# A change to a kernel

A Trainium2 kernel in raw Bass. Each change is traced through the code before it is run; then its result is given, and at the end why.

## The inputs

From the reference program:

~~~python
D_MODEL = 2048
BATCH = 1
SEQ = 512
DEPTH = 1
CHUNK = 64
EPS = 1e-6
SSM_WIDTH = D_MODEL // 4
SSM_GROUP = 16
SSM_GROUPS = SSM_WIDTH // SSM_GROUP
SSM_STATE = 64
MLSTM_WIDTH = D_MODEL - SSM_WIDTH
MLSTM_HEADS = 4
MLSTM_HEAD_DIM = MLSTM_WIDTH // MLSTM_HEADS
CONV_WIDTH = 4
PEER_HEADS = 8
PEER_QUERY_DIM = 256
PEER_NKEYS = 128
PEER_TOPK = 16
PEER_EXPERTS = PEER_NKEYS * PEER_NKEYS
PEER_TOKEN_BLOCK = 128
IN_SPLITS = (SSM_WIDTH, MLSTM_WIDTH, MLSTM_WIDTH, MLSTM_HEADS, MLSTM_HEADS, D_MODEL, D_MODEL)
IN_WIDTH = sum(IN_SPLITS)
IN_OFFSETS = tuple(int(o) for o in np.cumsum(IN_SPLITS)[:-1])
kernel_name = 'hybrid_s5_mlstm_peer_block'
~~~

The reference program's inputs, by name, type and shape:

~~~text
x: float32 [1, 512, 2048]
norm1_g: float32 [1, 2048]
w_in: float32 [1, 2048, 7688]
lam_re: float32 [1, 32, 64]
lam_im: float32 [1, 32, 64]
log_dt: float32 [1, 32]
b_re: float32 [1, 32, 64, 16]
b_im: float32 [1, 32, 64, 16]
c_re: float32 [1, 32, 16, 64]
c_im: float32 [1, 32, 16, 64]
d_skip: float32 [1, 512]
w_glu: float32 [1, 512, 4096]
conv_w: float32 [1, 4, 1536]
conv_b: float32 [1, 1536]
w_q: float32 [1, 4, 384, 384]
w_k: float32 [1, 4, 384, 384]
w_v: float32 [1, 4, 384, 384]
b_i: float32 [1, 4]
b_f: float32 [1, 4]
mh_gain: float32 [1, 1536]
mlstm_skip: float32 [1, 1536]
w_mlstm_out: float32 [1, 1536, 2048]
w_out: float32 [1, 2048, 2048]
norm2_g: float32 [1, 2048]
w_query: float32 [1, 2048, 2048]
key1: float32 [1, 8, 128, 128]
key2: float32 [1, 8, 128, 128]
expert_u: float32 [1, 16384, 2048]
expert_v: float32 [1, 16384, 2048]
norm_f_g: float32 [2048]
~~~

## The kernel

This version passes the check below. Parts that the changes do not touch are left out, as marked.

~~~python
from contextlib import ExitStack
import numpy as np
import concourse.bass as bass
from concourse import mybir
ALU = mybir.AluOpType
ACT = mybir.ActivationFunctionType
AX_X = mybir.AxisListType.X
F32 = mybir.dt.float32
F32R = mybir.dt.float32r
I32 = mybir.dt.int32
U32 = mybir.dt.uint32
P = 128
T = 512
D = 2048
KC = D // P
SSM_W, ML_W, HEADS, HD = 512, 1536, 4, 384
SC, MC, HC = SSM_W // P, ML_W // P, HD // P
TB = T // P
STATE, GROUP, GROUPS = 64, 16, 32
PH, NKEY, TOPK = 8, 128, 16
EPS = 1e-6
UNIT = 2048
U_SSM, U_XM, U_Z, U_GA, U_GB = 0, 4, 16, 28, 44
U_GLU, U_QKV, U_YB, U_WO = 60, 68, 76, 92
U_HEAD = 108
U_FILL = U_HEAD + 6 * PH
U_GATE = U_FILL + 4
U_LAST = U_GATE + 32
U_DOWN = U_LAST + 4
GROUPS_E = 32
N_FILL, N_GATE, N_LAST = 4 * PH, 4 * PH + 4, 4 * PH + 36
EARLY = (N_LAST + 4) // 4
U_PAIR = U_DOWN + 4 * (EARLY - 1)
N_STREAM = U_PAIR + 8 * (GROUPS_E - EARLY) + 4
O_GLU, O_QKV, O_YB, O_WO, O_UP = 60, 92, 132, 148, 164
V_G1, V_G2, V_GF, V_DSKIP, V_CW, V_CB, V_GAIN, V_SKIP = 0, 16, 32, 48, 52, 100, 112, 124
V_LRE, V_LIM, V_LDT, V_BI, V_BF, N_VEC = 136, 152, 168, 184, 185, 186
LOG2E, LN2_HI, LN2_LO = 1.4426950408889634, 0.693359375, -2.12194440e-4
ROUND = 12582912.0
HALF_PI = (1.5703125, 4.837512969970703125e-4, 7.54978995489188216e-8)
NEG_BIG = -3.0e38
S5_STEPS, ML_STEPS, PK_STEPS, PICK_STEPS = 164, 27, 67, 64
def build(nc, a, out_d):
    ctx = ExitStack()
    with ctx:
        base = (nc.sbuf_base + 63) // 64 * 64
        room = nc.sbuf_usable_end - base
        def S(name, shape, dt, kb):
            size = 4 * int(np.prod(shape[1:]))
            assert kb * 1024 + size <= room, (name, kb * 1024 + size, room)
            return nc.alloc_sbuf_tensor_at(name, shape, dt, offset=base + int(kb * 1024))
        def sem(name):
            return ctx.enter_context(nc.semaphore(name))
# ... lines 54 to 101 left out
        k_lo = S("k_lo", [P, HC, T], F32R, 114)
        v_hi = S("v_hi", [P, TB, HD], F32R, 120)
        v_lo = S("v_lo", [P, TB, HD], F32R, 126)
        p_hi = S("p_hi", [P, TB, T], F32R, 132)
        p_lo = S("p_lo", [P, TB, T], F32R, 140)
# ... lines 107 to 115 left out
        ex = S("ex", [P, 2, T], F32, 188)
        hh = S("hh", [P, HC, T], F32, 192)
        rd = S("rd", [P, T], F32, 198)
        gcol = S("gcol", [P, TB], F32, 200)
        mg_hi = S("mg_hi", [P, KC, T], F32R, 96)
# ... lines 121 to 133 left out
        tw = S("tw", [P, 256], F32, 196)
        v12 = S("v12", [P, 2, TB, TOPK], F32, 197)
        i12u = S("i12u", [P, 2, TB, TOPK], U32, 197.5)
        i12 = S("i12", [P, 2, TB, TOPK], F32, 198)
        cand = S("cand", [P, TB, TOPK, TOPK], F32, 88)
        eq = S("eq", [P, TB * TOPK, TOPK], F32, 92)
        tv = S("tv", [P, TB, TOPK], F32, 198.5)
        pos = S("pos", [P, TB, TOPK], U32, 198.75)
        ab_u = S("ab_u", [P, 2, TB, TOPK], U32, 199)
        ab = S("ab", [P, 2, TB, TOPK], F32, 199.5)
        ge = S("ge", [P, TB, TOPK], F32, 200)
        gz = S("gz", [P, 2, TB], F32, 200.25)
        slot = S("slot", [P, 3, TB, PH, TOPK], F32, 176)
        sgl = S("sgl", [P, 2, T], F32, 192)
        slot_t = S("slot_t", [P, 2, T], F32, 82)
        gate_hi = S("gate_hi", [P, T], F32R, 80)
        gate_lo = S("gate_lo", [P, T], F32, 86)
        hot_i = S("hot_i", [P, 2, 8, P], F32R, 48)
        hot_j = S("hot_j", [P, 2, 8, P], F32, 56)
        hot_jh = S("hot_jh", [P, 2, 8, P], F32R, 64)
        hot_jl = S("hot_jl", [P, 2, 8, P], F32R, 72)
        gst = S("gst", [P, 2, P, 32], F32, 160)
        gl = S("gl", [P, 2, T], F32, 196)
        gg = S("gg", [P, 2, 16, P], F32, 80)
        act_hi = S("act_hi", [P, 2, 4, T], F32R, 160)
        act_lo = S("act_lo", [P, 2, 4, T], F32R, 176)
        fin = S("fin", [P, 2, T], F32, 96)
        def bank(name):
            return ctx.enter_context(nc.psum_tensor(name, [P, T], F32))
        mm = [bank("mm0"), bank("mm1")]
        sb_ = [bank("sc0"), bank("sc1")]
        dn, st = bank("dn"), bank("st")
        pv = [bank("pv0"), bank("pv1")]
        vo = [pv[0], pv[1], sb_[0], sb_[1]]
        hsq = (ex[:, 0, :], ex[:, 1, :], pf[:, 0, :])
        eqs = (eq[:], cand[:].rearrange("p b k a -> p (b k) a"))
        spill = nc.dram_tensor("spill", (56, P, T), F32).ap()
        ya_d = nc.dram_tensor("ya_d", (KC, P, T), F32).ap()
        gates_d = nc.dram_tensor("gates_d", (3, HEADS, T), F32).ap()
        h2_d = nc.dram_tensor("h2_d", (P, KC, T), F32).ap()
        up_d = nc.dram_tensor("up_d", (4 * EARLY, P, T), F32).ap()
        g_d = nc.dram_tensor("g_d", (16, P, P, 32), F32).ap()
        raw_in = [sem("raw_in0"), sem("raw_in1")]
        hi_done, lo_done = sem("hi_done"), sem("lo_done")
        proj_done, proj_free = sem("proj_done"), sem("proj_free")
        vec_in, x_in = sem("vec_in"), [sem(f"x_in{i}") for i in range(4)]
        wif_in, craw_in = sem("wif_in"), sem("craw_in")
        const_done, onesr_done = sem("const_done"), sem("onesr_done")
        sq_done, ssq_done, rt_done, rs_done = sem("sq_done"), sem("ssq_done"), sem("rt_done"), sem("rs_done")
        xn_done, ahi_done, alo_done = sem("xn_done"), sem("ahi_done"), sem("alo_done")
        stage_out = [sem("stage_out0"), sem("stage_out1")]
        if_done, ge_sem, gates_done, gates_out = sem("if_done"), sem("ge_sem"), sem("gates_done"), sem("gates_out")
        coef_done, chunk_done, bc_in = sem("coef_done"), sem("chunk_done"), sem("bc_in")
        bu_done, bus_done, tab_done, rot_done = sem("bu_done"), sem("bus_done"), sem("tab_done"), sem("rot_done")
        prot_done, scan_done, out_r_done, out_i_done = sem("prot_done"), sem("scan_done"), sem("out_r_done"), sem("out_i_done")
        cm_done, yp_done, yg_done, yhi_done, ylo_done = sem("cm_done"), sem("yp_done"), sem("yg_done"), sem("yhi_done"), sem("ylo_done")
        sg_done, ya_done = sem("sg_done"), sem("ya_done")
        sa_in, ya_out = [sem("sa_in0"), sem("sa_in1")], [sem("ya_out0"), sem("ya_out1")]
        xm_in, sz_in, bcst_in = sem("xm_in"), sem("sz_in"), sem("bcst_in")
        cv_done, silu_done, xchi_done, xclo_done = sem("cv_done"), sem("silu_done"), sem("xchi_done"), sem("xclo_done")
        xmhi_done, xmlo_done = sem("xmhi_done"), sem("xmlo_done")
        qkv_hi_done = sem("qkv_hi_done")
        s_done, en_done, ex_done = sem("s_done"), sem("en_done"), sem("ex_done")
        pf_done, phi_done, plo_done = sem("pf_done"), sem("phi_done"), sem("plo_done")
        den_done, pv_done, pv_free, hz_done = sem("den_done"), sem("pv_done"), sem("pv_free"), sem("hz_done")
        mu_done, hc_done, hsq_done, var_done = sem("mu_done"), sem("hc_done"), sem("hsq_done"), sem("var_done")
        std_done, xs_done, hf_done, hfhi_done, hflo_done = sem("std_done"), sem("xs_done"), sem("hf_done"), sem("hfhi_done"), sem("hflo_done")
        yl_in = [sem("yl_in0"), sem("yl_in1")]
# ... lines 202 to 223 left out
        def _(sp):
            for i in range(4):
                sp.dma_start(x[:, 4 * i:4 * i + 4, :], a["xT"][:, 4 * i:4 * i + 4, :]).then_inc(x_in[i], 16)
            for k in range(2):
                sp.dma_start(raw[:, k, :], a["stream"][k]).then_inc(raw_in[k], 16)
            with sp.Fori(1, N_STREAM // 2) as m:
                for k in range(2):
                    sp.wait_ge(hi_done, 2 * m + k - 1)
                    sp.wait_ge(lo_done, 2 * m + k - 1)
                    sp.dma_start(raw[:, k, :], a["stream"][2 * m + k]).then_inc(raw_in[k], 16)
        @block.gpsimd
        def _(pool):
            n = [0]
            def step(ins):
                n[0] += 1
                ins.then_inc(pool_step, 1)
                pool.wait_ge(pool_step, n[0])
# ... lines 241 to 293 left out
            def conv_lo(h, c):
                pool.wait_ge(xchi_done, 3 * h + c + 1)
                pool.tensor_tensor(xc_lo[:, 3 * h + c, :], xcf[:, c % 2, :],
                                   xc_hi[:, 3 * h + c, :].bitcast(F32), ALU.subtract).then_inc(xclo_done, 1)
            for c in range(HC):
                conv_lo(0, c)
            def glu_block(p, b):
                pool.wait_ge(proj_free, O_GLU + 4 * p + 2 * b + 2)
                pool.wait_ge(sa_in[b], 16 * p + 16)
                pool.tensor_tensor(vt[:, b, :], vt[:, b, :], sa[:, b, :], ALU.mult).then_inc(ya_done, 1)
                pool.wait_ge(ya_done, 2 * p + b + 1)
                pool.dma_start(ya_d[2 * p + b], vt[:, b, :]).then_inc(ya_out[b], 16)
# ... lines 306 to 313 left out
            def z_gate(h):
                pool.wait_ge(sz_in, 16 * h + 16)
                for c in range(HC):
                    pool.wait_ge(pv_free, 3 * h + c + 1)
                    pool.tensor_tensor(hh[:, c, :], hh[:, c, :], sz[:, c, :], ALU.mult).then_inc(hz_done, 1)
            def skips(h):
                for c in range(HC):
                    if c >= 2:
                        pool.wait_ge(hf_done, 3 * h + c - 1)
                    pool.tensor_tensor(xcf[:, c % 2, :], xc_hi[:, 3 * h + c, :].bitcast(F32),
                                       xc_lo[:, 3 * h + c, :].bitcast(F32), ALU.add).then_inc(xs_done, 1)
            def key_unit_lo(h):
                m = U_QKV // 2 + h
                pool.wait_ge(lo_done, 2 * m + 1)
                pool.wait_ge(hi_done, 2 * m + 2)
                pool.tensor_tensor(wlo[:, 1, :], raw[:, 1, :], whi[:, 1, :].bitcast(F32), ALU.subtract)\
                    .then_inc(lo_done, 1)
            def xm_low(h):
                for c in range(HC):
                    pool.wait_ge(xmhi_done, 3 * h + c + 1)
                    pool.tensor_tensor(xm_lo[:, c, :], xmr[:, c, :], xm_hi[:, c, :].bitcast(F32), ALU.subtract)\
                        .then_inc(xmlo_done, 1)
            def head(h, first, last):
# ... lines 337 to 342 left out
                pool.wait_ge(en_done, 4 * h)
                pool.wait_ge(pv_free, 3 * h)
                pool.dma_start(m_bc[:], gates_d[1, h].partition_broadcast(P)).then_inc(bcst_in, 16)
                pool.dma_start(em_bc[:], gates_d[2, h].partition_broadcast(P)).then_inc(bcst_in, 16)
# ... lines 347 to 353 left out
                if not first:
                    pool.wait_ge(xclo_done, 3 * h + (3 if last else 6))
                    skips(h - 1)
                if not last:
# ... lines 358 to 387 left out
            def next_lo(m, k):
                nm, nk = (m, 1) if k == 0 else (m + 1, 0)
                pool.wait_ge(hi_done, 2 * nm + nk + 1)
                pool.tensor_tensor(wlo[:, nk, :], raw[:, nk, :], whi[:, nk, :].bitcast(F32), ALU.subtract)\
                    .then_inc(lo_done, 1)
            def indices(hd):
                for r in range(2):
                    pool.wait_ge(eq_done, 2 * hd + r + 1)
                    for tb in range(TB):
                        e = eqs[r][:, tb * TOPK:(tb + 1) * TOPK, :]
                        last = pool.tensor_tensor(
                            e, e, i12[:, r, tb, :].unsqueeze(1).to_broadcast([P, TOPK, TOPK]), ALU.mult)
                    last.then_inc(eqm_done, 1)
            def head_lo(hd, units):
                for n in units:
                    next_lo(U_HEAD // 2 + 3 * hd + n // 2, n % 2)
# ... lines 404 to 414 left out
            def hot_low(n, b):
                pool.wait_ge(hotj_done, n + 1)
                pool.tensor_tensor(hot_jl[:, b, :, :], hot_j[:, b, :, :],
                                   lo_cols[:, n, :].unsqueeze(2).to_broadcast([P, 8, P]), ALU.mult)\
                    .then_inc(hotl_done, 1)
# ... lines 420 to 459 left out
        def _(act):
            def met():
                act.wait_ge(const_done, 4)
            def split_hi(m, k, free=None):
                act.wait_ge(raw_in[k], 16 * m + 16)
                if free is not None:
                    act.wait_ge(*free)
                act.activation(whi[:, k, :], raw[:, k, :], ACT.Copy).then_inc(hi_done, 1)
            def next_hi(m, k, free):
                nm, nk = (m, 1) if k == 0 else (m + 1, 0)
                split_hi(nm, nk, free)
            def squares(r, src):
                for d in range(KC):
                    if 16 * r + d >= 2:
                        act.wait_ge(ssq_done, 16 * r + d - 1)
                    if r == 0 and d % 4 == 0:
                        act.wait_ge(x_in[d // 4], 16)
                    act.activation(sq[:, d % 2, :], src[:, d, :], ACT.Square).then_inc(sq_done, 1)
                act.wait_ge(ms_done, r + 1)
                act.activation(rs[:], ms[:], ACT.Sqrt).then_inc(rt_done, 1)
# ... lines 480 to 491 left out
            def spilled(m, k, func):
                next_hi(m, k, (proj_done, 2 * m + k))
                act.wait_ge(proj_done, 2 * m + k + 1)
                act.wait_ge(stage_out[k], 16 * (m - U_XM // 2))
                act.activation(stage[:, k, :], mm[k][:], func).then_inc(proj_free, 1)
                act.wait_ge(proj_free, 2 * m + k + 1)
                act.dma_start(spill[2 * m + k - U_XM], stage[:, k, :]).then_inc(stage_out[k], 16)
# ... lines 499 to 526 left out
            def conv_high(h, c):
                act.wait_ge(cv_done, 3 * h + c + 1)
                if c == 2:
                    act.wait_ge(xclo_done, 3 * h + 1)
                act.activation(xcf[:, c % 2, :], cv[:, c % 2, :], ACT.Silu).then_inc(silu_done, 1)
                met()
                act.wait_ge(silu_done, 3 * h + c + 1)
                act.activation(xc_hi[:, 3 * h + c, :], xcf[:, c % 2, :], ACT.Copy).then_inc(xchi_done, 1)
# ... lines 535 to 540 left out
            with act.Fori(0, 4) as q:
                for k in range(2):
                    next_hi(U_GLU // 2 + q, k, (proj_done, O_GLU + 8 * q + 4 * k))
                    for b in range(2):
                        act.wait_ge(proj_done, O_GLU + 8 * q + 4 * k + 2 * b + 2)
                        act.wait_ge(proj_free, O_GLU + 8 * q + 4 * k + 2 * b - 2)
                        act.activation(sgt[:, b, :], (mm, pv)[b][1][:], ACT.Sigmoid).then_inc(sg_done, 1)
            def xm_high(h):
                act.wait_ge(xm_in, 16 * h + 16)
                for c in range(HC):
                    act.activation(xm_hi[:, c, :], xmr[:, c, :], ACT.Copy).then_inc(xmhi_done, 1)
            def tail_squares(h):
                for c in range(HC):
                    act.wait_ge(hc_done, 3 * h + c + 1)
                    act.activation(hsq[c], hh[:, c, :], ACT.Square).then_inc(hsq_done, 1)
            def tail_root(h):
                act.wait_ge(msd_done, h + 1)
                act.activation(rs[:], cv[:, 0, :], ACT.Sqrt).then_inc(std_done, 1)
            def tail_high(h):
                for c in range(HC):
                    met()
                    act.wait_ge(hf_done, 3 * h + c + 1)
                    act.activation(xc_hi[:, 3 * h + c, :], hh[:, c, :], ACT.Copy).then_inc(hfhi_done, 1)
            def head(h, first, last):
                def qkv(j):
                    act.wait_ge(proj_done, O_QKV + 10 * h + j + 1)
                    src, scale = mm[j % 2][:], HD ** -0.5 if 3 <= j < 6 else 1.0
                    dst = q_hi[:, j, :] if j < 3 else k_hi[:, j - 3, :] if j < 6 else v_hi[:, j - 6, :]
                    act.activation(dst, src if j < 6 else src[:, 0:HD], ACT.Copy, scale=scale).then_inc(qkv_hi_done, 1)
                def weights(s):
                    act.wait_ge(en_done, 4 * h + s + 1)
                    act.activation(ex[:, s % 2, 0:T - P * s], ex[:, s % 2, 0:T - P * s], ACT.Exp).then_inc(ex_done, 1)
                def weighted_high(s):
                    act.wait_ge(pf_done, 4 * h + s + 1)
                    act.activation(p_hi[:, s, P * s:T], pf[:, s % 2, 0:T - P * s], ACT.Copy).then_inc(phi_done, 1)
# ... lines 576 to 638 left out
            def stored_up(half, k):
                n = 2 * half + k
                act.wait_ge(proj_done, O_UP + n + 1)
                act.wait_ge(up_out[k], 16 * half)
                act.activation(sgl[:, k, :], mm[k][:], ACT.Gelu_apprx_tanh).then_inc(proj_free, 1)
                act.wait_ge(proj_free, O_UP + n + 1)
                act.dma_start(up_d[n], sgl[:, k, :]).then_inc(up_out[k], 16)
            def queries(hd):
                m = U_HEAD // 2 + 3 * hd
                for k in range(2):
                    next_hi(m, k, (proj_done, O_UP + 4 * hd) if k == 0 else (qp_done, 2 * hd + 1))
                    act.wait_ge(qp_done, 2 * hd + k + 1)
                    act.wait_ge(sco_done, 2 * hd)
                    act.activation(qq_hi[:, k, :], pv[k][:], ACT.Copy).then_inc(qhi_done, 1)
            def ups(hd):
                m = U_HEAD // 2 + 3 * hd
                for jj in range(4):
                    next_hi(m + 1 + jj // 2, jj % 2,
                            (qp_done, 2 * hd + 2) if jj == 0 else (proj_done, O_UP + 4 * hd + jj))
                    stored_up(2 * hd + jj // 2, jj % 2)
            def softmax_exp(hd):
                act.wait_ge(gsub_done, hd + 1)
                act.activation(ge[:], ge[:], ACT.Exp).then_inc(gexp_done, 1)
# ... lines 662 to 694 left out
            def act_high(g, par, jj):
                act.activation(act_hi[:, par, jj, :], gl[:, jj % 2, :], ACT.Copy).then_inc(acthi_done, 1)
# ... lines 697 to 732 left out
        def _(dve):
            n = [0]
            def step(ins):
                n[0] += 1
                ins.then_inc(dve_step, 1)
                dve.wait_ge(dve_step, n[0])
            def stepper(s, at):
                k = [0]
                def one(ins, wait=True, apart=False):
                    k[0] += 1
                    ins.then_inc(s, 1)
                    if wait:
                        dve.wait_ge(s, at + k[0])
                    if apart:
                        carrier()
                return one, k
            def carrier():
                dve.sem_inc(waited, 1)
            def split_lo(m, k):
                dve.wait_ge(hi_done, 2 * m + k + 1)
                dve.tensor_tensor(wlo[:, k, :], raw[:, k, :], whi[:, k, :].bitcast(F32), ALU.subtract)\
                    .then_inc(lo_done, 1)
            def next_lo(m, k):
                nm, nk = (m, 1) if k == 0 else (m + 1, 0)
                split_lo(nm, nk)
            def newton(one, y, ms_, tmp):
                one(dve.tensor_tensor(tmp, y, y, ALU.mult))
                one(dve.tensor_tensor(tmp, tmp, ms_, ALU.mult))
                one(dve.tensor_scalar(tmp, tmp, -0.5, 1.5, ALU.mult, ALU.add))
                one(dve.tensor_tensor(y, y, tmp, ALU.mult))
            def norm_scale(r):
                dve.wait_ge(ssq_done, KC * (r + 1))
                dve.tensor_scalar(ms[:], st[:], 1.0 / D, EPS, ALU.mult, ALU.add).then_inc(ms_done, 1)
                dve.wait_ge(rt_done, r + 1)
                step(dve.reciprocal(rs[:], rs[:]))
                dve.wait_ge(ms_done, r + 1)
                newton(step, rs[:], ms[:], nt[:])
            def cols(v0, nv):
                return vec[:, v0:v0 + nv].rearrange("p (d o) -> p d o", o=1)
            dve.wait_ge(vec_in, 16)
            norm_scale(0)
            def xn(d):
                dve.scalar_tensor_tensor(x[:, d, :], x[:, d, :], cols(V_G1, KC)[:, d, :], rs[:],
                                         ALU.mult, ALU.mult).then_inc(xn_done, 1)
            def xlo(d):
                dve.wait_ge(ahi_done, d + 1)
                dve.tensor_tensor(hn_lo[:, d, :], x[:, d, :], hn_hi[:, d, :].bitcast(F32), ALU.subtract)\
                    .then_inc(alo_done, 1)
# ... lines 781 to 788 left out
            C = {}
            def col(name):
                if name not in C:
                    C[name] = len(C)
                return cw[:, C[name], :]
            def ts(o, i, s1, s2, o1, o2=None):
                step(dve.tensor_scalar(o, i, s1, s2, o1, o2) if o2 is not None else
                     dve.tensor_scalar(o, i, s1, None, o1))
            def tt(o, i, j, op):
                step(dve.tensor_tensor(o, i, j, op))
            def stt(o, i, s, j, o1, o2):
                step(dve.scalar_tensor_tensor(o, i, s, j, o1, o2))
            radius = col("radius")
            def exp_of(o, i):
                xx, nn, rr, qq = col("xx"), col("nn"), col("rr"), col("qq")
                ts(xx, i, -88.02, 89.0, ALU.max, ALU.min)
                ts(nn, xx, LOG2E, ROUND, ALU.mult, ALU.add)
                ts(nn, nn, -ROUND, None, ALU.add)
                stt(rr, nn, -LN2_HI, xx, ALU.mult, ALU.add)
                stt(rr, nn, -LN2_LO, rr, ALU.mult, ALU.add)
                ts(qq, rr, 1.0 / 5040, None, ALU.mult)
                for c in (1.0 / 720, 1.0 / 120, 1.0 / 24, 1.0 / 6, 0.5, 1.0):
                    stt(qq, qq, c, rr, ALU.add, ALU.mult)
                ts(xx.bitcast(I32), nn, 127.0, 8388608.0, ALU.add, ALU.mult)
                stt(o, qq, 1.0, xx, ALU.add, ALU.mult)
# ... lines 814 to 891 left out
            go, gm, g5 = (gout[0:HEADS, i, :] for i in range(3))
            ts(gi, pv[0][0:HEADS, :], vec[0:HEADS, V_BI:V_BI + 1], None, ALU.add)
            ts(gf, pv[0][32:32 + HEADS, :], vec[32:32 + HEADS, V_BF:V_BF + 1], None, ALU.add)
            dve.scalar_tensor_tensor(g1, gf, -1.0, gf, ALU.mult, ALU.max).then_inc(ge_sem, 1)
            with dve.Fori(U_Z // 2, U_GA // 2 - 1) as m:
# ... lines 897 to 917 left out
            with dve.Fori(0, SC) as c:
                one, count = stepper(s5_step, S5_STEPS * c)
                dve.wait_ge(chunk_done, c + 1)
                for k in range(4):
                    m = U_GA // 2 + 4 * c + k
                    next_lo(m, 0)
                    dve.wait_ge(out_i_done, 4 * c + k - 1 if k else 4 * c)
                    tc_, ts_ = tab[:, k % 2, 0, :], tab[:, k % 2, 1, :]
                    one(dve.memset(tc_[:, 0:1], 1.0), wait=False)
                    one(dve.memset(ts_[:, 0:1], 0.0))
                    for lv in range(9):
# ... lines 929 to 936 left out
                        if lv < 8:
                            one(ins)
                        else:
                            ins.then_inc(tab_done, 1)
                    dve.wait_ge(tab_done, 4 * c + k + 1)
# ... lines 942 to 964 left out
            def conv(one, h, c):
                dve.wait_ge(silu_done, 3 * h + 1 if c == 2 else 3 * h)
                o, i = cv[:, c % 2, :], xmr[:, c, :]
                tap = [cols(V_CW + MC * j, MC)[:, 3 * h + c, :] for j in range(4)]
                one(dve.tensor_scalar(o, i, tap[3], cols(V_CB, MC)[:, 3 * h + c, :], ALU.mult, ALU.add))
                for lag in (1, 2, 3):
                    ins = dve.scalar_tensor_tensor(o[:, lag:T], i[:, 0:T - lag], tap[3 - lag], o[:, lag:T],
                                                   ALU.mult, ALU.add)
                    if lag < 3:
                        one(ins)
                    else:
                        ins.then_inc(cv_done, 1)
            dve.wait_ge(xm_in, 16)
            for c in range(HC):
                conv(step, 0, c)
            with dve.Fori(0, 4) as q:
                for k in range(2):
                    next_lo(U_GLU // 2 + q, k)
                    for b in range(2):
                        f = 4 * q + 2 * k + b
                        dve.wait_ge(sg_done, f + 1)
                        dve.wait_ge(ya_out[b], 16 * (2 * q + k))
                        dve.tensor_tensor(vt[:, b, :], (mm, pv)[b][0][:], sgt[:, b, :], ALU.mult).then_inc(proj_free, 2)
            def centre(h):
                dve.wait_ge(mu_done, h + 1)
                for c in range(HC):
                    dve.scalar_tensor_tensor(hh[:, c, :], st[:], -1.0 / HD, hh[:, c, :], ALU.mult, ALU.add)\
                        .then_inc(hc_done, 1)
            def variance(h, conv_after):
                dve.wait_ge(var_done, h + 1)
                if conv_after:
                    dve.wait_ge(silu_done, 3 * h + 8)
                dve.tensor_scalar(cv[:, 0, :], dn[:], 1.0 / HD, EPS, ALU.mult, ALU.add).then_inc(msd_done, 1)
            def scale(one, h):
                dve.wait_ge(std_done, h + 1)
                one(dve.reciprocal(rs[:], rs[:]))
                newton(one, rs[:], cv[:, 0, :], cv[:, 1, :])
            def finish(one, h):
                for c in range(HC):
                    one(dve.tensor_tensor(hh[:, c, :], hh[:, c, :], rs[:], ALU.mult), wait=False)
                    dve.wait_ge(xs_done, 3 * h + c + 1)
                    one(dve.tensor_scalar(xcf[:, c % 2, :], xcf[:, c % 2, :], cols(V_SKIP, MC)[:, 3 * h + c, :], None,
                                          ALU.mult))
                    dve.scalar_tensor_tensor(hh[:, c, :], hh[:, c, :], cols(V_GAIN, MC)[:, 3 * h + c, :],
                                             xcf[:, c % 2, :], ALU.mult, ALU.add).then_inc(hf_done, 1)
                for c in range(HC):
                    dve.wait_ge(hfhi_done, 3 * h + c + 1)
                    dve.tensor_tensor(xc_lo[:, 3 * h + c, :], hh[:, c, :], xc_hi[:, 3 * h + c, :].bitcast(F32),
                                      ALU.subtract).then_inc(hflo_done, 1)
            def head(one, h, first, last):
                def qkv(j):
                    dve.wait_ge(qkv_hi_done, 10 * h + j + 1)
                    src = mm[j % 2]
                    if j < 3:
                        ins = dve.tensor_tensor(q_lo[:, j, :], src[:], q_hi[:, j, :].bitcast(F32), ALU.subtract)
                    elif j < 6:
                        ins = dve.scalar_tensor_tensor(k_lo[:, j - 3, :], src[:], HD ** -0.5,
                                                       k_hi[:, j - 3, :].bitcast(F32), ALU.mult, ALU.subtract)
                    else:
                        ins = dve.tensor_tensor(v_lo[:, j - 6, :], src[:, 0:HD], v_hi[:, j - 6, :].bitcast(F32),
                                                ALU.subtract)
                    ins.then_inc(proj_free, 1)
                def exponent(s):
                    dve.tensor_scalar(ex[:, s % 2, 0:T - P * s], m_bc[:, P * s:T], gcol[:, s:s + 1], 0.0,
                                      ALU.add, ALU.min).then_inc(en_done, 1)
                def weighted(s):
                    w = T - P * s
                    dve.wait_ge(ex_done, 4 * h + s + 1)
                    one(dve.tensor_tensor(ex[:, s % 2, 0:P], ex[:, s % 2, 0:P], tri[:], ALU.mult))
                    dve.wait_ge(s_done, 4 * h + s + 1)
                    dve.tensor_tensor(pf[:, s % 2, 0:w], sb_[s % 2][:, 0:w], ex[:, s % 2, 0:w], ALU.mult)\
                        .then_inc(pf_done, 1)
                def weighted_low(s):
                    dve.wait_ge(phi_done, 4 * h + s + 1)
                    dve.tensor_tensor(p_lo[:, s, P * s:T], pf[:, s % 2, 0:T - P * s],
                                      p_hi[:, s, P * s:T].bitcast(F32), ALU.subtract).then_inc(plo_done, 1)
# ... lines 1041 to 1053 left out
                    variance(h - 1, not last)
                dve.wait_ge(bcst_in, 48 * h + 48)
                exponent(0)
                exponent(1)
                weighted(0)
                weighted(1)
                qkv(6)
                weighted_low(0)
                exponent(2)
                qkv(7)
                weighted_low(1)
                exponent(3)
                weighted(2)
                qkv(8)
                weighted_low(2)
                weighted(3)
                qkv(9)
                weighted_low(3)
                dve.wait_ge(lo_done, U_QKV + 2 * h + 2)
                split_lo(U_QKV // 2 + h + 1, 0)
                if not first:
                    scale(one, h - 1)
                if not last:
                    conv(one, h + 1, 2)
                dve.wait_ge(den_done, h + 1)
                one(dve.scalar_tensor_tensor(rd[:], dn[:], -1.0, em_bc[:], ALU.mult, ALU.max))
                one(dve.tensor_tensor(rd[:], dn[:], rd[:], ALU.max))
                one(dve.reciprocal(rd[:], rd[:]))
                if not first:
                    finish(one, h - 1)
                dve.wait_ge(hflo_done, 3 * h)
                for c in range(HC):
                    dve.wait_ge(pv_done, 3 * h + c + 1)
                    dve.tensor_tensor(hh[:, c, :], pv[c % 2][:], rd[:], ALU.mult).then_inc(pv_free, 1)
            for b in range(2):
                dve.wait_ge(ya_out[b], 16 * 8)
            one, count = stepper(ml_step, 0)
            head(one, 0, True, False)
            steps0 = count[0]
            with dve.Fori(1, HEADS - 1) as h:
                one, count = stepper(ml_step, steps0 + ML_STEPS * (h - 1))
                head(one, h, False, False)
                assert count[0] == ML_STEPS, count
            one, count = stepper(ml_step, steps0 + ML_STEPS * (HEADS - 2))
            head(one, HEADS - 1, False, True)
            centre(HEADS - 1)
            variance(HEADS - 1, False)
            scale(one, HEADS - 1)
            finish(one, HEADS - 1)
            with dve.Fori(0, KC // 2) as p:
                for k in range(2):
                    next_lo(U_YB // 2 + p, k)
                    dve.wait_ge(yl_in[k], 32 * p + 32)
                    dve.wait_ge(proj_done, O_YB + 2 * p + k + 1)
                    dve.tensor_tensor(mt[:, k, :], mm[k][:], sbl[:, k, :], ALU.mult).then_inc(proj_free, 1)
                    dve.wait_ge(proj_free, O_YB + 2 * p + k + 1)
                    dve.tensor_tensor(mt[:, k, :], mt[:, k, :], yal[:, k, :], ALU.add).then_inc(mt_done, 1)
                    dve.wait_ge(mghi_done, 2 * p + k + 1)
                    dve.tensor_tensor(mg_lo[:, 2 * p + k, :], mt[:, k, :], mg_hi[:, 2 * p + k, :].bitcast(F32),
                                      ALU.subtract).then_inc(mglo_done, 1)
            with dve.Fori(0, KC // 2) as p:
                for k in range(2):
                    next_lo(U_WO // 2 + p, k)
                    dve.wait_ge(xr_in[k], 16 * p + 16)
                    dve.wait_ge(proj_done, O_WO + 2 * p + k + 1)
                    dve.tensor_tensor(h2[:, 2 * p + k, :], mm[k][:], xres[:, k, :], ALU.add).then_inc(proj_free, 1)
            norm_scale(1)
            def tn(d, k):
                dve.wait_ge(alo_done, KC + d - 1)
                dve.scalar_tensor_tensor(xt[:, k, :], h2[:, d, :], cols(V_G2, KC)[:, d, :], rs[:],
                                         ALU.mult, ALU.mult).then_inc(xn_done, 1)
            def tlo(d, k):
                dve.wait_ge(ahi_done, KC + d + 1)
                dve.tensor_tensor(t_lo[:, d, :], xt[:, k, :], t_hi[:, d, :].bitcast(F32), ALU.subtract)\
                    .then_inc(alo_done, 1)
# ... lines 1129 to 1138 left out
            def top16(one, vals, vo_, io_):
                width = vals.shape[-1]
                one(dve.max(vo_[:, 0:8], vals), apart=True)
                one(dve.max_index(io_[:, 0:8], vo_[:, 0:8], vals), wait=False)
                one(dve.match_replace(tw[:, 0:width], vo_[:, 0:8], vals, NEG_BIG), apart=True)
                one(dve.max(vo_[:, 8:16], tw[:, 0:width]), apart=True)
                one(dve.max_index(io_[:, 8:16], vo_[:, 8:16], tw[:, 0:width]), apart=True)
            def query_lo(hd):
                for k in range(2):
                    dve.wait_ge(qhi_done, 2 * hd + k + 1)
                    dve.tensor_tensor(qq_lo[:, k, :], pv[k][:], qq_hi[:, k, :].bitcast(F32), ALU.subtract)\
                        .then_inc(qlo_done, 1)
            def picks(one, hd):
# ... lines 1152 to 1172 left out
            def gates(one, hd):
                dve.wait_ge(gexp_done, hd + 1)
                one(dve.tensor_reduce(gz[:, 0, :], ge[:], AX_X, ALU.add))
                one(dve.reciprocal(gz[:, 1, :], gz[:, 0, :]))
                one(dve.tensor_tensor(slot[:, 0, :, hd, :], ge[:], gz[:, 1, :].unsqueeze(2)
                                      .to_broadcast([P, TB, TOPK]), ALU.mult), wait=False)
                for r in range(2):
                    dve.wait_ge(eqm_done, 2 * hd + r + 1)
                    dve.tensor_reduce(slot[:, 1 + r, :, hd, :], eqs[r].rearrange("p (b k) a -> p b k a", b=TB),
                                      AX_X, ALU.add).then_inc(slot_done, 1)
# ... lines 1183 to 1212 left out
            def gate(par, jj, num):
                g3 = gl[:, jj % 2, :].rearrange("p (n t) -> p n t", n=16)
                dve.tensor_tensor(g3, g3, gg[:, par, :, :].rearrange("p n (j t) -> p n j t", j=4)[:, :, jj, :],
                                  ALU.mult).then_inc(gated_done, 1)
            def act_low(par, jj, num):
                dve.wait_ge(acthi_done, num + 1)
                dve.tensor_tensor(act_lo[:, par, jj, :], gl[:, jj % 2, :], act_hi[:, par, jj, :].bitcast(F32),
                                  ALU.subtract).then_inc(actlo_done, 1)
            def add_down(g, jj):
                for b in range(4):
                    dve.wait_ge(v_done, 16 * g + 4 * jj + b + 1)
                    dve.tensor_tensor(h2[:, 4 * jj + b, :], h2[:, 4 * jj + b, :], vo[b][:], ALU.add)\
                        .then_inc(v_free, 1)
# ... lines 1226 to 1269 left out
        def _(pe):
            def mm3(out, lh, ll, rh, rl, start, stop):
                pe.matmul(out, lh, rh, start=start, stop=False)
                pe.matmul(out, lh, rl, start=False, stop=False)
                return pe.matmul(out, ll, rh, start=False, stop=stop)
            def w(k, c0, width=P):
                return whi[:, k, c0:c0 + width], wlo[:, k, c0:c0 + width]
            def proj(m, k, o, rh, rl, kc=KC, b=None, c0=0, wait=True):
                if wait:
                    pe.wait_ge(lo_done, 2 * m + k + 1)
                pe.wait_ge(proj_free, o - 1)
                out = mm[k if b is None else b][:]
                for d in range(kc):
                    last = mm3(out, *w(k, c0 + P * d), rh[:, d, :], rl[:, d, :], d == 0, d == kc - 1)
                last.then_inc(proj_done, 1)
            def sum_squares(r):
                for d in range(KC):
                    pe.wait_ge(sq_done, KC * r + d + 1)
                    pe.matmul(st[:], ones[:], sq[:, d % 2, :], start=(d == 0), stop=(d == KC - 1))\
                        .then_inc(ssq_done, 1)
            pe.wait_ge(const_done, 4)
            sum_squares(0)
            pe.wait_ge(lo_done, 1)
            for d in range(KC):
                pe.wait_ge(alo_done, d + 1)
                last = mm3(mm[0][:], *w(0, P * d), hn_hi[:, d, :], hn_lo[:, d, :], d == 0, d == KC - 1)
            last.then_inc(proj_done, 1)
            pe.wait_ge(lo_done, 2)
            for d in range(KC):
                last = mm3(mm[1][:], *w(1, P * d), hn_hi[:, d, :], hn_lo[:, d, :], d == 0, d == KC - 1)
            last.then_inc(proj_done, 1)
            for nu in (2, 3):
                proj(nu // 2, nu % 2, nu, hn_hi, hn_lo)
            pe.wait_ge(wif_in, 16)
            for d in range(KC):
                last = pe.matmul(pv[0][0:64, :], wif[:, d, :], x[:, d, :], start=(d == 0), stop=(d == KC - 1))
            last.then_inc(if_done, 1)
            with pe.Fori(U_XM // 2, U_GA // 2) as m:
                for k in range(2):
                    proj(m, k, 2 * m + k, hn_hi, hn_lo)
            def s5_out(c, k):
                pe.wait_ge(out_r_done, 4 * c + k + 1)
                pe.matmul(dn[32 * k:32 * k + 32, :], cc[:, 0, k, :], rout[:, 0, :], start=True, stop=False)
                pe.wait_ge(out_i_done, 4 * c + k + 1)
                pe.matmul(dn[32 * k:32 * k + 32, :], cc[:, 1, k, :], rout[:, 1, :], start=False, stop=True)\
                    .then_inc(cm_done, 1)
            with pe.Fori(0, SC) as c:
                for k in range(4):
                    m = U_GA // 2 + 4 * c + k
                    proj(m, 0, 2 * m, hn_hi, hn_lo)
                    if k:
                        s5_out(c, k - 1)
                    else:
                        pe.wait_ge(chunk_done, c + 1)
                        pe.wait_ge(bc_in, 16 * c + 16)
                        pe.wait_ge(ylo_done, c)
                    rows = slice(32 * k, 32 * k + 32)
                    pe.wait_ge(bus_done, 8 * c + 2 * k)
                    for r in range(2):
                        pe.matmul(sb_[r][:], bc[rows, r, :], uc[rows, :], start=True, stop=True).then_inc(bu_done, 1)
                    proj(m, 1, 2 * m + 1, hn_hi, hn_lo)
                s5_out(c, 3)
            pe.wait_ge(ylo_done, SC)
            pe.wait_ge(proj_free, O_GLU)
            with pe.Fori(0, 4) as q:
                for k in range(2):
                    pe.wait_ge(lo_done, U_GLU + 2 * q + k + 1)
                    for j in range(4):
                        pe.wait_ge(proj_free, O_GLU + 8 * q + 4 * k + 2 * (j // 2) - 2)
                        for d in range(SC):
                            last = mm3((mm, pv)[j // 2][j % 2][:], *w(k, 512 * j + P * d), y_hi[:, d, :], y_lo[:, d, :],
                                       d == 0, d == SC - 1)
                        last.then_inc(proj_done, 1)
            def mean(h):
                pe.wait_ge(hc_done, 3 * h)
                for c in range(HC):
                    pe.wait_ge(hz_done, 3 * h + c + 1)
                    last = pe.matmul(st[:], ones[:], hh[:, c, :], start=(c == 0), stop=(c == HC - 1))
                last.then_inc(mu_done, 1)
            def squares(h):
                for c in range(HC):
                    pe.wait_ge(hsq_done, 3 * h + c + 1)
                    last = pe.matmul(dn[:], ones[:], hsq[c], start=(c == 0), stop=(c == HC - 1))
                last.then_inc(var_done, 1)
            def head(h, first):
                ma = U_QKV // 2 + h
                o = O_QKV + 10 * h
                def qk(j):
                    pe.wait_ge(proj_free, o + j - 1)
                    for d in range(HC):
                        last = mm3(mm[j % 2][:], *w(j // 3, HD * d + P * (j % 3)), xc_hi[:, 3 * h + d, :],
                                   xc_lo[:, 3 * h + d, :], d == 0, d == HC - 1)
                    last.then_inc(proj_done, 1)
                def value(s):
                    pe.wait_ge(proj_free, o + 6 + s - 1)
                    for d in range(HC):
                        vh, vl = w(0, 3 * HD, HD) if d == 0 else w(1, (2 + d) * HD, HD)
                        ts_ = slice(P * s, P * s + P)
                        last = mm3(mm[s % 2][:, 0:HD], xm_hi[:, d, ts_], xm_lo[:, d, ts_], vh, vl, d == 0, d == HC - 1)
                    last.then_inc(proj_done, 1)
                def scores(s):
                    pe.wait_ge(pf_done, 4 * h + s - 1 if s >= 2 else 4 * h)
                    ks = slice(P * s, P * s + P)
                    for d in range(HC):
                        last = mm3(sb_[s % 2][:, 0:T - P * s], k_hi[:, d, ks], k_lo[:, d, ks],
                                   q_hi[:, d, P * s:T], q_lo[:, d, P * s:T], d == 0, d == HC - 1)
                    last.then_inc(s_done, 1)
                def den(s):
                    pe.wait_ge(plo_done, 4 * h + s + 1)
                    pe.matmul(dn[:, P * s:T], ones_r[:], p_hi[:, s, P * s:T], start=(s == 0), stop=False)
                    return pe.matmul(dn[:, P * s:T], ones_r[:], p_lo[:, s, P * s:T], start=False, stop=(s == TB - 1))
                pe.wait_ge(lo_done, 2 * ma + 1)
                pe.wait_ge(xclo_done, 3 * h + 3)
                for j in range(3):
                    qk(j)
                if not first:
                    mean(h - 1)
                pe.wait_ge(lo_done, 2 * ma + 2)
                for j in range(3, 6):
                    qk(j)
                if not first:
                    squares(h - 1)
                pe.wait_ge(proj_free, o + 6)
                scores(0)
                scores(1)
                pe.wait_ge(xmlo_done, 3 * h + 3)
                value(0)
                value(1)
                scores(2)
                value(2)
                scores(3)
                value(3)
                pe.wait_ge(msd_done, h)
                for s in range(TB):
                    last = den(s)
                last.then_inc(den_done, 1)
                pe.wait_ge(proj_free, o + 10)
                for c in range(HC):
                    pe.wait_ge(pv_free, 3 * h + 1 if c == 2 else 3 * h)
                    cs = slice(P * c, P * c + P)
                    for s in range(TB):
                        last = mm3(pv[c % 2][:, P * s:T], v_hi[:, s, cs], v_lo[:, s, cs],
                                   p_hi[:, s, P * s:T], p_lo[:, s, P * s:T], s == 0, s == TB - 1)
                    last.then_inc(pv_done, 1)
            pe.wait_ge(onesr_done, 1)
            head(0, True)
            with pe.Fori(1, HEADS) as h:
                head(h, False)
            mean(HEADS - 1)
            squares(HEADS - 1)
            pe.wait_ge(hflo_done, MC)
            with pe.Fori(0, KC // 2) as p:
                for k in range(2):
                    proj(U_YB // 2 + p, k, O_YB + 2 * p + k, xc_hi, xc_lo, MC)
            pe.wait_ge(mglo_done, KC)
            with pe.Fori(0, KC // 2) as p:
                for k in range(2):
                    proj(U_WO // 2 + p, k, O_WO + 2 * p + k, mg_hi, mg_lo)
            sum_squares(1)
            pe.wait_ge(alo_done, 2 * KC)
            pe.wait_ge(klo_done, 1)
            with pe.Fori(0, PH) as hd:
                m = U_HEAD // 2 + 3 * hd
                for k in range(2):
                    pe.wait_ge(lo_done, 2 * m + k + 1)
                    pe.wait_ge(qlo_done, 2 * hd)
                    for d in range(KC):
                        last = mm3(pv[k][:], *w(k, P * d), t_hi[:, d, :], t_lo[:, d, :], d == 0, d == KC - 1)
                    last.then_inc(qp_done, 1)
                proj(m + 1, 0, O_UP + 4 * hd, t_hi, t_lo)
                for k in range(2):
                    pe.wait_ge(qlo_done, 2 * hd + k + 1)
                    pe.wait_ge(sco_free, 2 * hd)
                    for tb in range(TB):
                        ts_ = slice(P * tb, P * tb + P)
                        last = mm3(sb_[k][:, ts_], qq_hi[:, k, ts_], qq_lo[:, k, ts_],
                                   key_hi[:, hd, k, :], key_lo[:, hd, k, :], True, True)
                    last.then_inc(sco_done, 1)
                for jj in (1, 2, 3):
                    proj(m + 1 + jj // 2, jj % 2, O_UP + 4 * hd + jj, t_hi, t_lo)
            for jj in range(4):
                if jj == 3:
                    pe.wait_ge(slot_done, 2 * PH)
                    pe.wait_ge(qlo_done, 2 * PH)
                    for v in range(3):
                        for tb in range(TB):
                            last = pe.transpose((dn, pv[0], pv[1])[v][:, P * tb:P * tb + P],
                                                slot[:, v, tb, :, :].rearrange("p h k -> p (h k)"), ident[:])
                        last.then_inc(tr_done, 1)
                proj((U_FILL + jj) // 2, jj % 2, O_UP + N_FILL + jj, t_hi, t_lo)
            pe.sem_inc(hot_used, 4)
            with pe.Fori(0, 16) as r:
                for s in range(2):
# ... lines 1463 to 1465 left out
                    for q in range(2):
                        for d in range(8 * q, 8 * q + 8):
                            last = mm3(mm[s][:], *w(s, P * d), t_hi[:, d, :], t_lo[:, d, :], d == 0, d == KC - 1)
                        if q == 1:
                            last.then_inc(proj_done, 1)
# ... lines 1471 to 1483 left out
            def down(k, g, par, m, v0):
                pe.wait_ge(lo_done, 2 * m + k + 1)
                pe.wait_ge(actlo_done, 4 * g + 4)
                for b in range(4):
                    pe.wait_ge(v_free, v0 + b + 1)
                    for jj in range(4):
                        last = mm3(vo[b][:], *w(k, 512 * jj + P * b), act_hi[:, par, jj, :],
                                   act_lo[:, par, jj, :], jj == 0, jj == 3)
                    last.then_inc(v_done, 1)
# ... lines 1493 to 1506 left out
def _blocks(w):
    din, f = w.shape
    return w.reshape(din // P, P, f // P, P).transpose(2, 1, 0, 3).reshape(f // P, P, din)
# ... lines 1510 to 1538 left out
    def put(at, x):
        x = x.reshape(-1, P).T
        v[:, at:at + x.shape[1]] = x
# ... lines 1542 to 1555 left out
def _s5_tables(i):
    b_tab = np.zeros((SC + 1, P, 2, P), np.float32)
    c_tab = np.zeros((P, 2, 16, 32), np.float32)
    for g in range(GROUPS):
        c, k, half = g // 8, g // 2 % 4, g % 2
        ch, st = 32 * k + GROUP * half, STATE * half
        for r, (b, cm) in enumerate((("b_re", "c_re"), ("b_im", "c_im"))):
            b_tab[c, ch:ch + GROUP, r, st:st + STATE] = i[b][0, g].T
            c_tab[st:st + STATE, r, g // 2, GROUP * half:GROUP * half + GROUP] = i[cm][0, g].T
    return b_tab, c_tab
def kernel(**inputs):
# ... lines 1567 to 1582 left out
    args = {n: nc.dram_tensor(n, v.shape, F32, kind="ExternalInput").ap() for n, v in arrays.items()}
    out = nc.dram_tensor("out", (P, KC, T), F32, kind="ExternalOutput").ap()
# ... lines 1585 to 1589 left out
~~~

## The check

Each version is built for the chip and then run in the instruction-level simulator with its race detector on. The run must end, and the outputs must be finite and agree with the reference within bounds. A version can fail by a data race, a semaphore race, a deadlock, NaN or inf, wrong values, a read of memory that it has not written, or a refusal by the build. The simulator fills memory that was never written with NaN and refuses most reads of bytes that still belong to an earlier tile. The race detector takes semaphore waits and drains, with what follows from them, as order. Queue order serves between TensorE's matmuls and transposes, except in the row-tile case below; on another engine it does not order a compute instruction's write after an earlier compute instruction's read, whatever the distance. It also counts as data races, when nothing orders them, two engines on one PSUM bank and 32-partition quadrant, reads included; two matmuls from different row tiles of one tiling mode into one bank and quadrant; and two Pool instructions in which different Q7 cores both read or both write the same 16 partitions, the cores being counted from each operand's start partition. A wait on an engine's compute instruction covers its earlier compute instructions. Most reads of SBUF or PSUM bytes last written under another tensor's name are refused, padding included.

## Change 1, to the kernel above

~~~diff
--- before.py
+++ after.py
@@ -164,6 +164,7 @@
         sb_ = [bank("sc0"), bank("sc1")]
         dn, st = bank("dn"), bank("st")
         pv = [bank("pv0"), bank("pv1")]
+        heads_out = [pv[0], pv[1], st]
         vo = [pv[0], pv[1], sb_[0], sb_[1]]
         hsq = (ex[:, 0, :], ex[:, 1, :], pf[:, 0, :])
         eqs = (eq[:], cand[:].rearrange("p b k a -> p (b k) a"))
@@ -1084,7 +1085,7 @@
                 dve.wait_ge(hflo_done, 3 * h)
                 for c in range(HC):
                     dve.wait_ge(pv_done, 3 * h + c + 1)
-                    dve.tensor_tensor(hh[:, c, :], pv[c % 2][:], rd[:], ALU.mult).then_inc(pv_free, 1)
+                    dve.tensor_tensor(hh[:, c, :], heads_out[c][:], rd[:], ALU.mult).then_inc(pv_free, 1)
             for b in range(2):
                 dve.wait_ge(ya_out[b], 16 * 8)
             one, count = stepper(ml_step, 0)
@@ -1404,11 +1405,12 @@
                     last = den(s)
                 last.then_inc(den_done, 1)
                 pe.wait_ge(proj_free, o + 10)
+                pe.wait_ge(pv_free, 3 * h)
+                pe.wait_ge(hc_done, 3 * h)
                 for c in range(HC):
-                    pe.wait_ge(pv_free, 3 * h + 1 if c == 2 else 3 * h)
                     cs = slice(P * c, P * c + P)
                     for s in range(TB):
-                        last = mm3(pv[c % 2][:, P * s:T], v_hi[:, s, cs], v_lo[:, s, cs],
+                        last = mm3(heads_out[c][:, P * s:T], v_hi[:, s, cs], v_lo[:, s, cs],
                                    p_hi[:, s, P * s:T], p_lo[:, s, P * s:T], s == 0, s == TB - 1)
                     last.then_inc(pv_done, 1)
             pe.wait_ge(onesr_done, 1)
~~~

### Trace

1. The diff, hunk by hunk.
 - Hunk 1 adds `heads_out = [pv[0], pv[1], st]`, a list over existing PSUM banks with no allocation.
 - Hunk 2: DVE reads `heads_out[c]` for `hh[:, c, :]`. Only c=2 moves, from pv0 to `st`.
 - Hunk 3: PE writes `heads_out[c]`. The per-c wait (`3 * h + 1 if c == 2 else 3 * h`) becomes `pv_free >= 3h` plus `hc_done >= 3h` before the loop.

2. Legality. `st` is [P, T] F32, one 2 KiB bank, the same shape as pv0. The matmul fills columns P*s to T, with s=0 covering all 512 under `start`. DVE reads one PSUM operand and takes `rd` from SBUF, so the operands are legal. At every c the bytes are written by `mm3` under the name `st` before `pv_done` allows the read.

3. The removed wait. For c=2 it protected pv0 from being overwritten while chunk 0 was unread. Chunk 2 no longer touches pv0. Chunks 0 and 1 need the previous head's reads, and `pe.wait_ge(pv_free, 3 * h)` gives them: 0, 3, 6, 9 for h=0..3. That closes the removal.

4. Who else uses `st`? The printed users are `sum_squares(r)`, read by `norm_scale`; `mean(h)`, read by `centre(h)`; and now chunk 2, read by DVE under `pv_free`. For h=0 the old content is the norm sum. DVE reads it before any `alo_done`, and PE has already waited on `alo_done`. That is closed.

5. Can chunk 2 of head h overwrite the mean of head h-1 before `centre(h-1)` has read it? `pe.wait_ge(hc_done, 3 * h)` requires all three `centre` instructions of heads 0..h-1. At h=1 that is 3 and at h=3 it is 9. Closed by that wait. It brings no cycle on the printed lines: `mean(h-1)` is issued earlier on PE, and `centre(h-1)` needs only `mu_done >= h` and its place in the DVE order. The exact place of `centre` in the DVE head is left out, but `variance(h - 1, not last)`, which needs the squares of its output, is printed before `exponent(0)`, well before the `pv_done` waits.

6. The reverse direction: can `mean(h-1)` overwrite `st` before DVE has read chunk 2 of head h-1? Its waits are `hc_done >= 3(h-1)`, then for c=0 `hz_done >= 3(h-1)+1`. In Pool's `z_gate`, that increment follows `pv_free >= 3(h-1)+1`, the chunk 0 read only. So `mean` itself does not cover the chunk 2 read, which is `pv_free = 3h`.

7. Does anything earlier on PE cover it inside the loop? `mean(h - 1)` comes after `qk(2)`, which waits `proj_free >= o + 1`. With o = 92+10h, at h=1 that is 103: the first `qkv` of DVE's head 1 has finished. DVE issues that after all three `heads_out` reads of head 0, and a wait on an engine's compute instruction covers its earlier compute instructions. The same holds at h=2 (113) and h=3 (123). So `mean(0)`, `mean(1)` and `mean(2)` are ordered.

8. The last trip. After the loop PE runs `mean(HEADS - 1)` directly, with no `qk` between. It waits `hc_done >= 9`, already met, and `hz_done >= 10` for c=0, then issues `pe.matmul(st[:], ones[:], hh[:, 0, :], start=True...)`. `hz_done = 10` needs `pv_free >= 10`, the read of pv0. DVE's read of `st` is the increment to `pv_free = 12`, after `pv_done >= 12`.

9. Could another wait reach 12? Pool's `z_gate(3)` takes `pv_free` 10, 11, 12 one trip at a time; `hz_done = 10` comes before the later two. `sz_in` concerns the loaded z tile. The call site is left out and is not guessed at; the printed chain stops at 10. PE's last chunk waits and its own `pv_done` increment do not wait for DVE either.

10. Timing. Pool can gate `hh[:, 0, :]` while PE computes chunks 1 and 2. When chunk 2 ends, DVE's read of `st` begins on `pv_done = 12`, and PE may start `mean(3)` on the same bank. The Trainium skill's PSUM page says the hardware does not arbitrate: a TensorE write and a VectorE read in one bank and quadrant collide, and the reader mostly gets wrong data. A start matmul would also replace chunk 2 before it is read.

11. Remaining places. `squares(3)` in `dn` comes after `hsq_done`, which follows `centre(3)`, and is untouched. `sum_squares(1)` on `st` comes long after `centre(3)`. In PEER, `vo` uses the pv banks as before.

12. Forecast. Heads 0 to 2 are ordered through `qk(2)`; after head 3 the mean's first write to `st` is not ordered after DVE's read of chunk 2. The race detector should meet that data race on `st` first; wrong values would follow behind it.

Verdict before the run: it fails with a data race (chance of passing: 5 in 100).

### Result

The version failed with a data race.

~~~text
PsumBankConflict: PSUM bank conflict (core 0): PE WRITE(st) and the earlier DVE READ(st) both use PSUM bank 5, partitions 0-31, and nothing orders them: the earlier instruction is DVE instruction #1247 and engine PE is only synchronized with DVE instructions through #1245.
Prior Instruction I-4436 : DVE TensorTensor wait:S[pv_done]>=12 out=[dt.float32@hh_112_set+1024:[[1536, 128], [1, 512]]] in=[dt.float32@st_set:[[512, 128], [1, 512]], dt.float32@rd_113_set:[[512, 128], [1, 512]]] op=AluOpType.mult  update:S[pv_free]++1
Current Instruction I-7323 :  PE Matmult wait:S[hz_done]>=10 out=[dt.float32@st_set:[[512, 128], [1, 512]]] in=[dt.float32@hh_112_set:[[1536, 128], [1, 512]], dt.float32@ones_53_set:[[128, 128], [1, 128]]] start_tensor_calc=True stop_tensor_calc=False tile_size=(128, 128) tile_position=(0, 0) 
~~~

## Trying a fix

Step 8 found this fault: the matmul waiting on `hz_done` >= 10 is `mean(HEADS - 1)`, ordered only through DVE #1245, while read #1247 of `st` completes `pv_free` = 12. `mean` must wait for all three reads; placed there, the wait serves every caller.

~~~diff
--- before.py
+++ after.py
@@ -1344,4 +1344,5 @@
             def mean(h):
                 pe.wait_ge(hc_done, 3 * h)
+                pe.wait_ge(pv_free, 3 * h + 3)
                 for c in range(HC):
                     pe.wait_ge(hz_done, 3 * h + c + 1)
~~~

The new wait reaches 12 for the last mean, so DVE's read of chunk 2 is ordered before the write to `st`. For earlier heads `qk(2)` already implies the count. No cycle is expected: the DVE reads need `pv_done`, issued earlier on PE, and `hflo_done` of an earlier head. No counter or allocation changes; a second fault in left-out lines is the small remaining risk. Chance of passing: 93 in 100.

The patched version passed the check.

The run confirms that no race remains in the simulator; the patched version was not run on a chip. The patch cures the fault and keeps chunk 2 in `st`. It gives up the start of the last mean beside the remaining DVE reads, which the bank's reuse requires. Inside the loop the new wait is already met through `qk(2)`, so it adds no order there. By the printed lines, a wait for `pv_free` >= 12 placed only before `mean(HEADS - 1)` would give the same order.

## Why change 1 failed

The deciding rule comes from the Trainium skill's PSUM page: a TensorE write and a VectorE read in one bank and quadrant need a semaphore between them. In the kernel before the change chunk 2 lay in pv0, so DVE had no head output to read from `st`, and `hc_done` kept `mean` behind the previous `centre`. A chip is exposed too, to a collision or to an overwrite before the read; not run there.

The trace in hindsight. The forecast was right, with the right cause. Step 8, with step 9's count of ten, decided it.

Two wordings are false. Step 2: "At every c the bytes are written by `mm3` under the name `st`"; only c=2 uses `st`, c=0 and c=1 use pv0 and pv1. Step 9: the last chunk waits "do not wait for DVE either"; `pv_free >= 9` and `hc_done >= 9` are DVE increments, but stop short of 12.

Steps 5 and 7 lean partly on the left-out start of the DVE head. The passing run settles step 5's doubt over a cycle for the patched version. No second fault showed.

To carry over. When a result moves into a PSUM bank that another matmul sequence reuses, follow that sequence's first write to the read of the moved result, and check the call after the loop separately, since waits inside the loop may have supplied the order.
